# Three-product value matmuls for all eight chunk-attention heads, with split operands placed in reused `hd` tags

A Trainium2 kernel in Tile, reviewed for correctness before it was run.

## The reference

~~~python
import jax, jax.numpy as jnp
from jax import lax
import numpy as np
D_MODEL = 2048
BATCH = 1
SEQ = 256
DEPTH = 2
CHUNK = 64
LEFT_CHUNKS = 8
BAND = (LEFT_CHUNKS + 1) * CHUNK
MAX_REL = 128
N_MEM = 256
MIX_WIDTH = D_MODEL
A_WIDTH = MIX_WIDTH // 2
A_HEADS = 8
A_HEAD_DIM = A_WIDTH // A_HEADS
B_WIDTH = MIX_WIDTH // 4
B_HEADS = 4
B_DV = B_WIDTH // B_HEADS
B_DK = B_DV // 2
B_KEY_WIDTH = B_HEADS * B_DK
GATE_RANK = 16
GATE_TAU = 16.0
M_WIDTH = MIX_WIDTH // 4
M_HEADS = 4
M_HEAD_DIM = M_WIDTH // M_HEADS
IN_SPLITS = (A_WIDTH, A_WIDTH, A_WIDTH, A_WIDTH,
             B_KEY_WIDTH, B_KEY_WIDTH, B_WIDTH, B_WIDTH, GATE_RANK,
             M_WIDTH, M_WIDTH)
IN_WIDTH = sum(IN_SPLITS)
VALUE_SPLITS = (2, 6)
DEEPNORM_ALPHA = (2.0 * DEPTH) ** 0.25
DEEPNORM_BETA = (8.0 * DEPTH) ** -0.25
LN_EPS = 1e-5
RMS_EPS = 1e-6
NEG_INF = -1e30
kernel_name = "hybrid_chunk_attn_gla_mem_deepnorm"
def layer_norm(x, g, b):
    xf = x.astype(jnp.float32)
    mu = jnp.mean(xf, axis=-1, keepdims=True)
    var = jnp.mean(jnp.square(xf - mu), axis=-1, keepdims=True)
    y = (xf - mu) * lax.rsqrt(var + LN_EPS) * g.astype(jnp.float32) + b.astype(jnp.float32)
    return y.astype(x.dtype)
def chunk_band_attention(q, k, v, rel_table):
    B, S, H, Dh = q.shape
    nc = S // CHUNK
    qc = q.reshape(B, nc, CHUNK, H, Dh)
    pad = ((0, 0), (LEFT_CHUNKS * CHUNK, 0), (0, 0), (0, 0))
    kp = jnp.pad(k, pad).reshape(B, nc + LEFT_CHUNKS, CHUNK, H, Dh)
    vp = jnp.pad(v, pad).reshape(B, nc + LEFT_CHUNKS, CHUNK, H, Dh)
    k_band = jnp.concatenate([kp[:, i:i + nc] for i in range(LEFT_CHUNKS + 1)], axis=2)
    v_band = jnp.concatenate([vp[:, i:i + nc] for i in range(LEFT_CHUNKS + 1)], axis=2)
    scores = jnp.einsum('bnqhd,bnkhd->bnhqk', qc, k_band).astype(jnp.float32) * (Dh ** -0.5)
    dist = jnp.arange(CHUNK)[:, None] + LEFT_CHUNKS * CHUNK - jnp.arange(BAND)[None, :]
    rel_idx = jnp.clip(dist, -MAX_REL, MAX_REL) + MAX_REL
    bias = rel_table[:, rel_idx].astype(jnp.float32)
    key_chunk = jnp.arange(nc)[:, None] - LEFT_CHUNKS + (jnp.arange(BAND) // CHUNK)[None, :]
    valid = key_chunk >= 0
    scores = jnp.where(valid[None, :, None, None, :], scores + bias[None, None], NEG_INF)
    p = jax.nn.softmax(scores, axis=-1).astype(v.dtype)
    out = jnp.einsum('bnhqk,bnkhd->bnqhd', p, v_band)
    return out.reshape(B, S, H, Dh)
def gla_chunk_recurrence(q, k, v, log_g):
    B, S, H, DK = q.shape
    DV = v.shape[-1]
    nc = S // CHUNK
    f32 = jnp.float32
    def to_chunks(t):
        return jnp.moveaxis(t.astype(f32).reshape(B, nc, CHUNK, H, t.shape[-1]), 1, 0)
    qs = to_chunks(q * (DK ** -0.5))
    ks, vs, gs = to_chunks(k), to_chunks(v), to_chunks(log_g)
    def step(state, inp):
        qc, kc, vc, gc = inp
        b = jnp.cumsum(gc, axis=1)
        decay = jnp.exp(-jnp.abs(b[:, :, None] - b[:, None, :]))
        attn = jnp.einsum('bihd,bjhd,bijhd->bhij', qc, kc, decay)
        o_intra = jnp.einsum('bhij,bjhv->bihv', attn, vc)
        o_inter = jnp.einsum('bihd,bhdv->bihv', qc * jnp.exp(b), state)
        b_last = b[:, -1]
        k_dec = kc * jnp.exp(b_last[:, None] - b)
        new_state = jnp.exp(b_last)[..., None] * state + jnp.einsum('bjhd,bjhv->bhdv', k_dec, vc)
        return new_state, o_intra + o_inter
    state0 = jnp.zeros((B, H, DK, DV), f32)
    _, out = lax.scan(step, state0, (qs, ks, vs, gs))
    return jnp.moveaxis(out, 0, 1).reshape(B, S, H, DV)
def memory_attention(q, mk, mv):
    s = jnp.einsum('bshd,bmhd->bhsm', q, mk).astype(jnp.float32) * (q.shape[-1] ** -0.5)
    p = jax.nn.softmax(s, axis=-1).astype(mv.dtype)
    return jnp.einsum('bhsm,bmhd->bshd', p, mv)
def hybrid_layer(x, mem, w_in, rel_table, gate_w, gate_b, gla_norm_g, w_mem_kv, w_out, ln_g, ln_b):
    B, S, _ = x.shape
    h = x @ w_in
    cuts = [int(c) for c in np.cumsum(IN_SPLITS)[:-1]]
    a_q, a_k, a_v, a_z, b_q, b_k, b_v, b_z, b_lr, m_q, m_z = jnp.split(h, cuts, axis=-1)
    heads_a = lambda t: t.reshape(B, S, A_HEADS, A_HEAD_DIM)
    y_a = chunk_band_attention(heads_a(a_q), heads_a(a_k), heads_a(a_v), rel_table).reshape(B, S, A_WIDTH)
    gate_logit = (b_lr @ gate_w + gate_b).astype(jnp.float32)
    log_g = jax.nn.log_sigmoid(gate_logit) / GATE_TAU
    heads_k = lambda t: t.reshape(B, S, B_HEADS, B_DK)
    o_b = gla_chunk_recurrence(heads_k(b_q), heads_k(b_k), b_v.reshape(B, S, B_HEADS, B_DV), heads_k(log_g))
    o_b = o_b * lax.rsqrt(jnp.mean(jnp.square(o_b), axis=-1, keepdims=True) + RMS_EPS) * gla_norm_g.astype(jnp.float32)
    y_b = o_b.reshape(B, S, B_WIDTH).astype(x.dtype)
    mkv = mem @ w_mem_kv
    mk, mv = jnp.split(mkv, 2, axis=-1)
    heads_m = lambda t: t.reshape(t.shape[0], t.shape[1], M_HEADS, M_HEAD_DIM)
    y_m = memory_attention(heads_m(m_q), heads_m(mk), heads_m(mv)).reshape(B, S, M_WIDTH)
    y = jnp.concatenate([y_a * jax.nn.silu(a_z), y_b * jax.nn.silu(b_z), y_m * jax.nn.silu(m_z)], axis=-1)
    out = y @ w_out
    return layer_norm(DEEPNORM_ALPHA * x + out, ln_g, ln_b)
def setup_inputs(seed: int = 0) -> dict:
    key = jax.random.key(seed)
    ks = jax.random.split(key, 12)
    f32 = jnp.float32
    x = jax.random.normal(ks[0], (BATCH, SEQ, D_MODEL), f32)
    mem = jax.random.normal(ks[1], (N_MEM, D_MODEL), f32)[None].repeat(BATCH, axis=0) \
        + 0.1 * jax.random.normal(ks[2], (BATCH, N_MEM, D_MODEL), f32)
    col_scale = jnp.concatenate([
        jnp.full((n,), DEEPNORM_BETA if i in VALUE_SPLITS else 1.0, f32) for i, n in enumerate(IN_SPLITS)])
    w_in = jax.random.normal(ks[3], (DEPTH, D_MODEL, IN_WIDTH), f32) * (D_MODEL ** -0.5) * col_scale
    a_rel_bias = 0.1 * jax.random.normal(ks[4], (DEPTH, A_HEADS, 2 * MAX_REL + 1), f32)
    b_gate_w = jax.random.normal(ks[5], (DEPTH, GATE_RANK, B_KEY_WIDTH), f32) * (GATE_RANK ** -0.5)
    b_gate_b = 0.1 * jax.random.normal(ks[6], (DEPTH, B_KEY_WIDTH), f32)
    b_norm_g = 1.0 + 0.02 * jax.random.normal(ks[7], (DEPTH, B_DV), f32)
    kv_scale = jnp.concatenate([jnp.ones((M_WIDTH,), f32), jnp.full((M_WIDTH,), DEEPNORM_BETA, f32)])
    w_mem_kv = jax.random.normal(ks[8], (DEPTH, D_MODEL, 2 * M_WIDTH), f32) * (D_MODEL ** -0.5) * kv_scale
    w_out = jax.random.normal(ks[9], (DEPTH, MIX_WIDTH, D_MODEL), f32) * (MIX_WIDTH ** -0.5) * DEEPNORM_BETA
    ln_g = 1.0 + 0.02 * jax.random.normal(ks[10], (DEPTH, D_MODEL), f32)
    ln_b = 0.02 * jax.random.normal(ks[11], (DEPTH, D_MODEL), f32)
    return {"x": x, "mem": mem, "w_in": w_in, "a_rel_bias": a_rel_bias, "b_gate_w": b_gate_w,
            "b_gate_b": b_gate_b, "b_norm_g": b_norm_g, "w_mem_kv": w_mem_kv, "w_out": w_out,
            "ln_g": ln_g, "ln_b": ln_b}
def reference(x, mem, w_in, a_rel_bias, b_gate_w, b_gate_b, b_norm_g, w_mem_kv, w_out, ln_g, ln_b):
    h = x
    for l in range(DEPTH):
        h = hybrid_layer(h, mem, w_in[l], a_rel_bias[l], b_gate_w[l], b_gate_b[l], b_norm_g[l],
                         w_mem_kv[l], w_out[l], ln_g[l], ln_b[l])
    return h
_drawn_inputs = setup_inputs
def setup_inputs(seed=0):
    import zlib
    import numpy as np
    out = dict(_drawn_inputs(seed))
    spreads = {}
    factors = {'mem': 7.456,
     'a_rel_bias': 8.0,
     'b_gate_w': 3.844,
     'b_gate_b': 8.0,
     'b_norm_g': 8.0,
     'w_mem_kv': 6.515}
    for name, (base, spread) in spreads.items():
        noise = np.random.default_rng([zlib.crc32(name.encode()), seed]).standard_normal(out[name].shape)
        drawn = base * np.exp(spread * noise) if base else spread * noise
        out[name] = __import__('jax').numpy.asarray(drawn.astype(out[name].dtype))
    for name, factor in factors.items():
        out[name] = (out[name] * factor).astype(out[name].dtype)
    return out
~~~

## The kernel before

This version passed the check below.

Parts that the change does not touch are left out, as marked.

~~~python
import math
from contextlib import ExitStack
import concourse.bass as bass
import concourse.tile as tile
from concourse import mybir
from concourse._compat import with_exitstack
F32 = mybir.dt.float32
F32R = mybir.dt.float32r
I32 = mybir.dt.int32
U8 = mybir.dt.uint8
AF = mybir.ActivationFunctionType
ALU = mybir.AluOpType
AX = mybir.AxisListType
PE = mybir.EngineType.PE
DVE = mybir.EngineType.DVE
P = 128
D = 2048
T = 256
L = 2
CH = 64
NEG = -1e30
ALPHA = (2.0 * L) ** 0.25
LN_EPS = 1e-5
RMS_EPS = 1e-6
LEVELS = (32, 16, 8, 4, 2, 1)
WO_N = 4
G_MK, G_MV, G_BQK, G_AQ0, G_AK0, G_AQ1, G_AK1, G_MQ, G_BZ, G_AZ0, G_AZ1, G_MZ, G_WO = range(13)
AHEAD = 4000
# ... lines 29 to 35 left out
):
    nc = tc.nc
    pe, dve, act, pool, sp = nc.tensor, nc.vector, nc.scalar, nc.gpsimd, nc.sync
    ctx.enter_context(tc.manual_schedule(engines={PE, mybir.EngineType.SP, mybir.EngineType.Pool}))
    waiting, active, side, done, now, linear = [], [], [], set(), [0], []
    def tick(share=1.0):
        now[0] += share
        for e in [e for e in side if e[1] <= now[0]]:
            side.remove(e)
            after = next(e[0], None)
            if after is not None:
                side.append((e[0], now[0] + after))
            else:
                done.add(e[0])
        while True:
            while waiting and len(active) < (3 if all(g in done for g in linear) else 2):
                active.append((waiting.pop(0), 0))
            due = [e for e in active if e[1] <= now[0]]
            if not due:
                return
            active.remove(due[0])
            g = due[0][0]
            after = next(g, None)
            if after is not None:
                active.append((g, now[0] + after))
                return
            done.add(g)
    def finish(gens):
        while not all(g in done for g in gens):
            tick()
    def enter(name, bufs=1, **kw):
        return ctx.enter_context(tc.tile_pool(name=name, bufs=bufs, **kw))
# ... lines 68 to 70 left out
    wp = enter("wp", 4)
    hd = enter("hd", 1)
    tp = enter("tp", 3)
    sc = enter("sc", 8)
    sm = enter("sm", 1)
    psd = enter("psd", 2, space=bass.MemoryType.PSUM)
# ... lines 77 to 79 left out
    def nm(s):
        uid[0] += 1
        return f"{s}_{uid[0]}"
    def mm(o, l, r, start, stop):
        pe.matmul(o, l, r, start=start, stop=stop, skip_group_check=True)
    def bank():
        return psa.tile([P, 512], F32, name=nm("bk"), tag="bk")
    def scratch(shape, dtype=F32):
        return sc.tile(shape, dtype, name=nm("sc"), tag="sc")
    def small(shape, tag, bufs=1):
        return sm.tile(shape, F32, name=nm(tag), tag=tag, bufs=bufs)
    ident = cst.tile([P, P], F32, name="ident")
    lmask = cst.tile([P, 6, CH], U8, name="lmask")
    eps = cst.tile([P, 3], F32, name="eps")
    def operand():
        x = opp.tile([P, 4, 2, T], F32R, name=nm("x"), tag="x")
# ... lines 96 to 101 left out
    def load_quarter(src):
        with tc.high_priority(AHEAD):
            raw = wp.tile([P, 4, T], F32, name=nm("raw"), tag="raw")
# ... lines 105 to 108 left out
    def piece(src, n, kp=2, home=None, behind=lambda ins: ins):
        with tc.high_priority(AHEAD):
            raw = wp.tile([P, kp, n], F32, name=nm("raw"), tag="raw")
            if home is None:
                hi, lo = (wp.tile([P, kp, n], F32R, name=nm(w), tag=w) for w in ("wh", "wl"))
            else:
                hi, lo = home
            hs, ls, rs = hi, lo, raw
            if isinstance(src, list) and all(len(part.shape) == 2 for part in src):
                h = len(src)
                flat = raw.rearrange("p k n -> p (k n)")
                for i, part in enumerate(src):
# ... lines 121 to 138 left out
    def first_pieces(p, x):
# ... lines 140 to 143 left out
        raws, his, los = ([wp.tile([P, 2, 512], dt, name=nm(n), tag=n) for _ in range(2)]
                          for n, dt in (("raw", F32), ("wh", F32R), ("wl", F32R)))
        def x_part(j):
# ... lines 147 to 150 left out
            else:
                parts(x[0][:, j], x[1][:, j], xraw[:, j])
        def split(i, at):
            parts(his[i][at], los[i][at], raws[i][at])
        if p < 2:
            with tc.manual_schedule(engines={DVE, mybir.EngineType.Activation}):
# ... lines 157 to 162 left out
                for k in range(2):
                    x_part(slice(j0 + k, j0 + k + 1))
                    for i, at in enumerate(cuts[k]):
                        if i or len(cuts[k]) == 1:
                            sp.dma_start(raws[0][at], vsrc[at])
                        split(0, at)
                    sp.dma_start(raws[1][:, k].rearrange("p (h n) -> p h n", h=2), ksrc[:, k])
                    split(1, (slice(None), k))
        else:
            with tc.high_priority(AHEAD):
                x_part(slice(j0, j0 + 2))
                cuts = [(slice(None), k) for k in range(2)] if p == 2 else [slice(None)]
                for at in cuts:
                    sp.dma_start(raws[0][at], vsrc[at])
                    split(0, at)
                for h in range(2):
                    sp.dma_start(raws[1][:, :, h * 256:(h + 1) * 256], ksrc[:, :, h])
                split(1, slice(None))
        return list(zip(his, los))
    def first_memory(mv, each):
        memq = []
        accv = psd.tile([P, 2, 512], F32, name=nm("acc"), tag="acc")
        acck = psd.tile([P, 2, 512], F32, name=nm("acc"), tag="acc")
        def values_of(p, w, *kk):
            if p == 0 and kk == (0,):
                (wh, wl), (xh, xl, _) = w, memq[0]
                for cs in (slice(0, 256), slice(256, 512)):
                    for i, (a, b) in enumerate(((xh, wh), (xl, wh), (xh, wl))):
                        for t in range(2):
                            mm(accv[:, t, cs], a[:, 0, t * P:(t + 1) * P], b[:, 0, cs], i == cs.start == 0, False)
                return
            as_piece([accv[:, t] for t in range(2)], memq, w, p * 2, kk)
# ... lines 195 to 218 left out
    def as_products(o, t, xq, w, kt, kk, first=0):
        wh, wl = w
        xh, xl, _ = xq[kt // 4]
        j, ts = kt % 4, slice(t * P, (t + 1) * P)
        mm(o, xh[:, j, ts], wh[:, kk], kt == first, False)
        mm(o, xl[:, j, ts], wh[:, kk], False, False)
        mm(o, xh[:, j, ts], wl[:, kk], False, kt == 15)
    def as_piece(o, xq, w, kt0, kks=range(2)):
        wh, wl = w
        for low in range(2):
            for kk in kks:
                xh, xl, _ = xq[(kt0 + kk) // 4]
                j = (kt0 + kk) % 4
                for t in range(2):
                    ts = slice(t * P, (t + 1) * P)
                    if low:
                        mm(o[t], xh[:, j, ts], wl[:, kk], False, kt0 + kk == 15)
                    else:
                        mm(o[t], xh[:, j, ts], wh[:, kk], kt0 + kk == 0, False)
                        mm(o[t], xl[:, j, ts], wh[:, kk], False, False)
    def as_group(src, xq, n, kp=2, first=None, need={}, pinned=0):
        acc = psd.tile([P, 2, 512], F32, name=nm("acc"), tag="acc")
        for pc in range(16 // kp):
            if first is not None and pc % 2 == 0:
                xq.append(load_quarter(first[pc // 2]))
            finish(need.get(pc, ()))
# ... lines 245 to 257 left out
    def gla_inputs(l):
        gw = sm.tile([P, 256], F32R, name=nm("gw"), tag="gw")
        raw = hd.tile([48, 256], F32, name=nm("gwraw"), tag="pairs0")
# ... lines 261 to 270 left out
    def gla(gw, gb, ng, gq, gk, lrT, dg, asv, ys):
        yraw = ys[0]
        gqf = gq.rearrange("p b t -> p (b t)")
        gkf = gk.rearrange("p b t -> p (b t)")
        pairs = [hd.tile([P, 4, CH], F32, name=nm("pairs"), tag=f"pairs{par}") for par in range(2)]
        def products(kl, ql, pb):
            for t in range(2):
                for b in range(2):
                    for half in range(2):
                        for par in range(2):
                            rs = slice(par * 64, par * 64 + 64)
                            c0 = b * T + t * P + half * CH
                            mm(pb[par][half * CH:(half + 1) * CH, (t * 2 + b) * CH:(t * 2 + b + 1) * CH],
                               kl[rs, c0:c0 + CH], ql[rs, c0:c0 + CH], True, True)
        def keep(lev, pb):
            for par in range(2):
                pv = pb[par].rearrange("p (g c) -> p g c", c=CH)
                dve.copy_predicated(pairs[par], lmask[:, lev].unsqueeze(1).to_broadcast([P, 4, CH]), pv)
        eye = scratch([P, CH])
        dve.tensor_tensor(eye, ident[:, :CH], ident[:, CH:], op=ALU.add)
# ... lines 291 to 294 left out
        yield 4
        pl = bank()
        for b in range(2):
            mm(pl[:, b * T:(b + 1) * T].rearrange("p (t a j) -> p t a j", t=2, j=32), gw[:, b * P:(b + 1) * P],
               lrT.rearrange("p a (t j) -> p t a j", t=2), True, True)
        xx = scratch([P, 512])
        for b in range(2):
            act.activation(xx[:, b * T:(b + 1) * T], pl[:, b * T:(b + 1) * T], AF.Identity, bias=gb[:, b:b + 1])
        na = scratch([P, 512])
        dve.scalar_tensor_tensor(na, xx, -1.0, xx, op0=ALU.mult, op1=ALU.min)
# ... lines 305 to 307 left out
        b_ = hd.tile([P, 512], F32, name=nm("b"), tag="gb_")
# ... lines 309 to 312 left out
        bc = b_.rearrange("p (g c) -> p g c", c=CH)
        def decayed(s, home=None):
            kl, ql = (scratch([P, 512]) for _ in range(2)) if home is None else home
            bm = b_.rearrange("p (g c) -> p g c", c=2 * s)
            dve.tensor_tensor(ql.rearrange("p (g c) -> p g c", c=2 * s), bm,
# ... lines 318 to 333 left out
        qe = hd.tile([P, 512], F32, name=nm("qe"), tag="qe")
        dve.tensor_tensor(qe, gqf, eb, op=ALU.mult)
        kd = scratch([P, 512])
        dve.tensor_tensor(kd.rearrange("p (g c) -> p g c", c=CH),
# ... lines 338 to 340 left out
        kdT = hd.tile([P, 4, P], F32, name=nm("kdT"), tag="st")
# ... lines 342 to 345 left out
        def neighbours():
# ... lines 347 to 357 left out
            home = drm.tile([P, 16], F32, name=nm("home"), tag="home16")
            pool.dma_start(home, sums)
            near = near.rearrange("p (r c) -> p r c", r=2)
            def reads():
                for h in range(4):
                    pool.dma_start(back[h * 32:(h + 1) * 32].rearrange("p (d g) -> p d g", d=4),
                                   home[:, h * 4:h * 4 + 4].rearrange("(d j) g -> j d g", d=4))
                yield 2
                parts_of = back.rearrange("p (r i b t) -> p i r b t", r=2, i=2, b=2)
                dve.tensor_tensor(near.rearrange("p r (t b) -> p r b t", t=2), parts_of[:, 0], parts_of[:, 1], op=ALU.add)
            side.append((reads(), now[0] + 2))
            return near
        def levels(which):
            pb = [[bank() for _ in range(2)] for _ in which[::2]]
            halves = [[p[:, i % 2 * 256:i % 2 * 256 + 256] for p in pb[i // 2]] for i in range(len(which))]
            for lev, half in zip(which, halves):
                products(*decay[lev], half)
            return halves
# ... lines 376 to 385 left out
        for t in range(2):
            for b in range(2):
                for half in range(2 - t):
                    rs = slice(half * 64, half * 64 + 64)
                    for par in range(2):
                        h, g = 2 * b + par, b * 2 + t
                        mm(kv[half][par * 64:par * 64 + 64, (t * 2 + b) * P:(t * 2 + b + 1) * P],
                           kdT[rs, par * 2:par * 2 + 2].rearrange("p a (j g) -> p g (a j)", g=4)[:, g],
                           asv[rs, t, 16 + h * P:16 + (h + 1) * P], True, True)
        keep(4, halves[0])
        for par in range(2):
            dve.copy_predicated(pairs[par], lmask[:, 5].unsqueeze(1).to_broadcast([P, 4, CH]),
                                near[:, par].unsqueeze(2).to_broadcast([P, 4, CH]))
        st = hd.tile([P, 3, 2, P], F32, name=nm("st"), tag="st")
        for c in range(3):
            t = c // 2
            src = kv[c % 2].rearrange("p (g c) -> p g c", c=P)[:, t * 2:t * 2 + 2]
            if c == 0:
                dve.tensor_copy(st[:, 0], src)
            else:
                for b in range(2):
                    dve.scalar_tensor_tensor(st[:, c, b], st[:, c - 1, b], elast[:, b * 4 + c:b * 4 + c + 1],
                                             src[:, b], op0=ALU.mult, op1=ALU.add)
        yield 4
        on = [yraw[:, 2 * par:2 * par + 2].rearrange("p c (g d) -> p (c g) d", d=P) for par in range(2)]
        ms = small([P, 8], "ms")
        sq = scratch([P, P])
        po = [bank() for _ in range(2)]
        far = [bank() for _ in range(2)]
        at = [slice(i * CH, (i + 1) * CH) for i in range(2)]
        for t in range(2):
            for b in range(2):
                g = t * 2 + b
                for half in range(2):
                    for par in range(2):
                        h = 2 * b + par
                        mm(po[half][at[par], g * P:(g + 1) * P], pairs[par][at[half], g],
                           asv[at[half], t, 16 + h * P:16 + (h + 1) * P], g == 0, False)
        for odd, even in ((1, 2), (3, None)):
            for b in range(2):
                for c in (odd, even):
                    if c is not None:
                        for par in range(2):
                            g = (c // 2) * 2 + b
                            half = c % 2
                            o = (po[half] if half == par else far[par])[at[half], g * P:(g + 1) * P]
                            first = half != par and b == 0 and c < 3
                            if g == c == 3:
                                o, first = far[par][:CH, :P], par == 0
                            mm(o, qe[at[par], b * T + c * CH:b * T + (c + 1) * CH], st[at[par], c - 1, b], first, True)
        for par in range(2):
            for half in range(2):
                act.copy(on[par][at[half]], po[half][at[par]].rearrange("p (g c) -> p g c", c=P))
            half = 1 - par
            gs = slice(0, 3) if half else slice(2, 4)
            for r, o in ((on[par][at[half], gs], far[par][at[half]].rearrange("p (g c) -> p g c", c=P)[:, gs]),
                         (on[par][CH:, 3], far[par][:CH, :P])):
                dve.tensor_tensor(r, r, o, op=ALU.add)
            for g in range(4):
                act.activation(sq, on[par][:, g], AF.Square, scale=1.0 / math.sqrt(P),
                               accum_out=ms[:, par * 4 + g:par * 4 + g + 1])
        yield 2
        rr = small([P, 8], "rr")
        rsqrt(rr, ms, 8, 1)
        for par in range(2):
            dve.tensor_tensor(on[par], on[par], rr[:, par * 4:par * 4 + 4].unsqueeze(2).to_broadcast([P, 4, P]), op=ALU.mult)
    def gla_gate(acc, yraw):
        accv = acc.rearrange("p t (b r d) -> p r t b d", b=2, r=2)
        for par in range(2):
            sz = scratch([P, 2, 2, P])
            act.activation(sz, accv[:, par], AF.Silu)
            on = yraw[:, 2 * par:2 * par + 2].rearrange("p t (b d) -> p t b d", d=P)
            dve.tensor_tensor(on, on, sz, op=ALU.mult)
    def gla_turned(yraw, ng, y):
        yT = []
        for par in range(2):
            yT.append(hd.tile([P, 4, P], F32, name=nm("yT"), tag=("gq", "gk")[par]))
            turned(P, (yT[par], yraw[:, 2 * par:2 * par + 2].rearrange("p t d -> p (t d)")))
            yield 2 + 8 * par
        for par in range(2):
            for t in range(2):
                for b in range(2):
                    hi, lo = (x.rearrange("p k (t a j) -> p k t a j", t=2, j=32)[:, b * 2 + par, t] for x in y[:2])
                    src = yT[par].rearrange("p a (t b j) -> p t b a j", t=2, j=32)[:, t, b]
                    placed_here(act.activation(hi, src, AF.Copy, scale=ng[:, 0:1]))
                    placed_here(dve.scalar_tensor_tensor(lo, src, ng[:, 0:1], hi.bitcast(F32), op0=ALU.mult, op1=ALU.subtract))
            yield 1
    def gated(zT, yraw, heads, y):
        while not all(h in done for h in heads):
            yield 1
        for j in range(0, 4, 2):
            gz = scratch([P, 2, T])
            for t in range(2):
                z, o, r = (zT[:, t].rearrange("p a (k j) -> p k a j", j=32)[:, j:j + 2],
                           *(x[:, :, t * P:(t + 1) * P].rearrange("p k (a j) -> p k a j", j=32) for x in (gz, yraw[:, j:j + 2])))
                placed_here(dve.tensor_tensor(o, z, r, op=ALU.mult))
            parts(y[0][:, j:j + 2], y[1][:, j:j + 2], gz, placed_here)
    def placed(raw, place):
        if place is not None:
            for t in range(2):
                place(raw[:, t].rearrange("p a (g j) -> p g a j", j=32),
                      lambda x: x[:, :, t * P:(t + 1) * P].rearrange("p g (a j) -> p g a j", j=32))
        return
        yield
    def turned(n, *todo, order="p b (g j) -> p g b j"):
        homes = []
        for _, src in todo:
            blocks = scratch([P, 4, n])
            dve.transpose(blocks.rearrange(order, j=32), src.rearrange("p (g b j) -> p g b j", b=4, j=32))
            homes.append(drm.tile([P, 4, n], F32, name=nm("home"), tag=f"home{n}"))
            pool.dma_start(homes[-1], blocks)
        def reads():
            for (dst, _), home in zip(todo, homes):
                for b in range(4):
                    pool.dma_start(dst[b * 32:(b + 1) * 32], home[:, b].rearrange("(a i) n -> i a n", a=4))
            return
            yield
        side.append((reads(), now[0] + 2))
    SCALE = P ** -0.5
    def a_head(h, load_bias, bias, q, k, asv, y):
        pb = bank()
        pv = pb.rearrange("p (a j) -> p a j", j=32)
        mm(pv[:, 0:4], q[:, 0:128], k[:, 0:4], True, True)
        mm(pv[:, 4:12], q[:, 128:256], k, True, True)
        s = scratch([P, 384])
        dve.scalar_tensor_tensor(s, pb[:, :384], SCALE, bias[h], op0=ALU.mult, op1=ALU.add)
        mx = small([P, 2], "mx", 4)
        zs = small([P, 2], "zs", 4)
        own = (slice(0, 128), slice(128, 384))
        for t in range(2):
            dve.tensor_reduce(mx[:, t:t + 1], s[:, own[t]], AX.X, ALU.max, negate=True)
        for t in range(2):
            act.activation(s[:, own[t]], s[:, own[t]], AF.Exp, bias=mx[:, t:t + 1], accum_out=zs[:, t:t + 1])
        dve.reciprocal(zs, zs)
        for t in range(2):
            dve.tensor_scalar(s[:, own[t]], s[:, own[t]], zs[:, t:t + 1], None, op0=ALU.mult)
        pT = tp.tile([P, 4, 96], F32, name=nm("pT"), tag="pT")
        turned(96, (pT, s))
        v0 = 528 + h * P
        pv = pT.rearrange("p a (g j) -> p g a j", j=32)
        made = []
        def split():
            for n, src in ((256, pv[:, 0:2]), (P, asv[:, 0, v0:v0 + P])):
                both = hd.tile([P, 2 * n], F32R, name=nm("sc"), tag=(("gq", "gk") if n == 256 else ("pairs0", "pairs1"))[h % 2])
                made.append((both[:, :n], both[:, n:]))
                hi, lo = (x.rearrange("p (t a j) -> p t a j", t=2, j=32) if n == 256 else x for x in made[-1])
                parts(hi, lo, src, placed_here)
            return
            yield
        three = h in (0, 1, 7)
        if three:
            side.append((split(), now[0] + (7 if h else 9)))
        yield 9
        if h < 4:
            load_bias(h + 4)
        po = bank()
        if three:
            while not made:
                yield 1
            (ph, pl), (vh, vl) = made
            mm(po[:, :256], vh, ph, True, False)
            mm(po[:, :256], vl, ph, False, False)
            mm(po[:, :256], vh, pl, False, False)
        else:
            mm(po[:, :256].rearrange("p (t a j) -> p t a j", t=2, j=32), asv[:, 0, v0:v0 + P], pv[:, 0:2], True, False)
        mm(po[:, P:256].rearrange("p (a j) -> p a j", j=32), asv[:, 1, v0:v0 + P], pv[:, 2], False, True)
        act.copy(y, po[:, :256])
        yield 2
    def m_head(h, q, mk, mv, y, laid):
        while not all(g in done for g in laid):
            yield 1
        pb = bank()
        for t in range(2):
            o = pb[:, t * 256:(t + 1) * 256]
            qh, ql = (x[:, h, t * P:(t + 1) * P] for x in q)
            kh, kl = (x[:, h] for x in mk)
            mm(o, qh, kh, True, False)
            mm(o, ql, kh, False, False)
            mm(o, qh, kl, False, True)
        mx = small([P, 2], "mx", 4)
        zs = small([P, 2], "zs", 4)
        dve.tensor_reduce(mx, pb.rearrange("p (t m) -> p t m", t=2), AX.X, ALU.max, negate=True)
        dve.tensor_scalar(mx, mx, SCALE, None, op0=ALU.mult)
        s = scratch([P, 2, 256])
        for t in range(2):
            act.activation(s[:, t], pb[:, t * 256:(t + 1) * 256], AF.Exp, bias=mx[:, t:t + 1], scale=SCALE, accum_out=zs[:, t:t + 1])
        dve.reciprocal(zs, zs)
        for t in range(2):
            dve.tensor_scalar(s[:, t], s[:, t], zs[:, t:t + 1], None, op0=ALU.mult)
        pT = hd.tile([P, 4, 128], F32, name=nm("pT"), tag="qe" if h % 2 else "gb_")
        turned(128, (pT, s.rearrange("p t m -> p (t m)")))
        yield 10
        ph, pl = scratch([P, 2, 256], F32R), scratch([P, 2, 256], F32R)
        for t in range(2):
            parts(*(x.rearrange("p m (t a j) -> p t m a j", t=2, j=32)[:, t] for x in (ph, pl)),
                  pT.rearrange("p a (t m j) -> p t m a j", t=2, j=32)[:, t], placed_here)
        yield 2
        po = bank()
        for m in range(2):
            vh, vl = (x[:, m, h * P:(h + 1) * P] for x in mv)
            mm(po[:, 0:256], vh, ph[:, m], m == 0, False)
            mm(po[:, 0:256], vl, ph[:, m], False, False)
            mm(po[:, 0:256], vh, pl[:, m], False, m == 1)
        act.copy(y, po[:, :256])
        yield 2
    def landed(x, xT, q, gT):
        hi, lo, _ = x
        xv = xT.rearrange("p t a (k j) -> p k t a j", j=32)
        for j in range(0, 4, 2):
            y = scratch([P, 2, T])
            for jj in range(2):
                kt = q * 4 + j + jj
                src, g, b = xv[:, j + jj], gT[:, kt:kt + 1], gT[:, 16 + kt:17 + kt]
                o = y[:, jj].rearrange("p (t a j) -> p t a j", t=2, j=32)
                if jj == 0:
                    placed_here(act.activation(o, src, AF.Identity, bias=b, scale=g))
                else:
                    placed_here(dve.tensor_scalar(o, src, g, b, op0=ALU.mult, op1=ALU.add))
            parts(hi[:, j:j + 2], lo[:, j:j + 2], y, placed_here)
            yield 1
    def transposed(xq, gbT):
        raw, gT = gbT
        pt = bank()
        pe.transpose(pt[:, :P], raw, ident)
        dve.tensor_copy(gT, pt[:, :32])
        for q in range(1):
            x = operand()
            hi, lo, _ = x
            xq.append(x)
            for j in range(0, 4, 2):
                pt = bank()
                y = scratch([P, 2, T])
                for jj in range(2):
                    kt = q * 4 + j + jj
                    for t in range(2):
                        pe.transpose(pt[:, jj * T + t * P:jj * T + (t + 1) * P], res[:, t, kt * P:(kt + 1) * P], ident)
                with tc.high_priority(AHEAD // 4):
                    for jj in range(2):
                        kt = q * 4 + j + jj
                        src, g, b = pt[:, jj * T:(jj + 1) * T], gT[:, kt:kt + 1], gT[:, 16 + kt:17 + kt]
                        if jj == 0:
                            act.activation(y[:, jj], src, AF.Identity, bias=b, scale=g)
                        else:
                            dve.tensor_scalar(y[:, jj], src, g, b, op0=ALU.mult, op1=ALU.add)
                    parts(hi[:, j:j + 2], lo[:, j:j + 2], y)
                yield 1
    def restored(gb):
        for n in range(WO_N):
            for t in range(2):
                r = res[:, t, columns(n)]
# ... lines 636 to 664 left out
    def norm_columns(l):
        raw = hd.tile([P, P], F32, name=nm("gbrow"), tag="pairs0")
# ... lines 667 to 669 left out
        return raw, hd.tile([P, 32], F32, name=nm("gbT"), tag="pairs1")
    def norm_rows(l, rows):
        for i in range(2):
            cs = slice(i * 1024, (i + 1) * 1024)
            raw, hi, lo, both = (hd.tile([P, 1024], F32R if j else F32, name=nm("gbrow"), tag="qk", bufs=4)
# ... lines 675 to 680 left out
            for at in (0, 4):
                pool.dma_start(both[at:at + 2], hi[:2])
                pool.dma_start(both[at + 2:at + 4], lo[:2])
            rows.append(both)
    def norm_last(accs, rest, stats, gb, rows, more):
        n = WO_N - 1
        mvt, rstd = [], []
        nparts = hd.tile([P, P], F32R, name="nparts", tag="qe")
        nt = sm.tile([P, 2, 4], F32R, name="nt1", tag="nt1")
# ... lines 690 to 705 left out
        def scales_and_rows():
            t = 1
            dve.bn_aggr(mvt[t], stats[:, t])
            both = small([P, 4], "rs_u1")
            half, quarter, v, r = (both[:, i:i + 1] for i in range(4))
            act.activation(half, mvt[t][:, 1:2], AF.Sqrt, bias=eps[:, 2:3], scale=0.25)
            dve.tensor_scalar(quarter, mvt[t][:, 1:2], LN_EPS, 0.25, op0=ALU.add, op1=ALU.mult)
# ... lines 713 to 723 left out
        def offsets(i, o):
            mm(o, nparts[:8], rows[i // 2][:8, i % 2 * 512:i % 2 * 512 + 512], False, True)
        def store(t, cs, queue=sp):
            queue.dma_start(out[t * P:(t + 1) * P, cs], res[:, t, cs])
# ... lines 728 to 732 left out
        with tc.manual_schedule(engines={DVE, mybir.EngineType.Activation}):
# ... lines 734 to 739 left out
            with tc.high_priority(AHEAD):
# ... lines 741 to 743 left out
                o = [psd.tile([P, 2, 512], F32, name=nm("acc"), tag="acc")[:, 0], bank(), bank()]
                for i in (1, 2, 0):
                    mm(o[i], ident, res[:, 1, columns(i)], True, False)
                r = res[:, 1, n * 512 + 256:n * 512 + 512]
                dve.tensor_tensor(r, r, rest, op=ALU.add)
# ... lines 749 to 767 left out
    for _ in range(9):
        mm(idle[:, :P], zeros, zeros, True, True)
    res = per.tile([P, 2, D], F32, name="res")
    early = res.rearrange("p t d -> p (t d)").rearrange("p (q j t) -> p q j t", q=4, t=T)
# ... lines 772 to 774 left out
    for l in range(L):
# ... lines 776 to 779 left out
        def laid_out(acc, raw, place, later=9):
            raw = raw.rearrange("p (t a) n -> p t a n", t=2) if raw.shape[2] == P else raw.rearrange("p (t a) (b n) -> p t (a b) n", t=2, n=P)
            turned(P, *((raw[:, t], acc[:, t]) for t in range(2)))
            gen = placed(raw, place)
            side.append((gen, now[0] + (6 if place is None else later)))
            return [gen]
        mk = [per.tile([P, 4, T], F32R, name=nm("mk"), tag=f"mk{i}") for i in range(2)]
        mv = [per.tile([P, 2, 512], F32R, name=nm("mv"), tag=f"mv{i}") for i in range(2)]
        xq = []
        if l == 0:
            def each(p):
                if p in (2, 4, 6, 7):
                    xq.append(resident_quarter(len(xq), xT[len(xq)]))
            raw = hd.tile([P, 4, T], F32, name=nm("qk"), tag="qk", bufs=4)
            laid_out(first_memory(mv, each), raw, lambda src, at: parts(at(mk[0]), at(mk[1]), src, placed_here))
        else:
# ... lines 796 to 799 left out
            def rest():
                for q, xT in turns.items():
                    xq.append(operand())
                    yield from landed(xq[q], xT, q, gbT[1])
            side.append((rest(), now[0] + 6))
            raw = hd.tile([P, 4, T], F32, name=nm("qk"), tag="qk", bufs=4)
            mkey = staged(G_MK, memq, raw, lambda src, at: parts(at(mk[0]), at(mk[1]), src, placed_here), 12)
            finish(gens[:1])
        gq = hd.tile([P, 2, T], F32, name=nm("gq"), tag="gq")
        gk = hd.tile([P, 2, T], F32, name=nm("gk"), tag="gk")
        raw = hd.tile([P, 4, T], F32, name=nm("qk"), tag="qk", bufs=4)
        def place(src, at):
            placed_here(act.mul(at(gq), src[:, :2], 0.125))
            placed_here(dve.tensor_copy(at(gk), src[:, 2:]))
        acc = as_group(halves(G_BQK), xq, 512, pinned=0 if l else 1)
        early_gens = laid_out(acc, raw, place)
# ... lines 816 to 823 left out
        if l == 0:
            sp.dma_start(ident, ident_d)
            lm = wp.tile([P, 6, CH], I32, name="lm", tag="raw")
            sp.dma_start(lm, lmask_d)
            dve.tensor_copy(lmask, lm)
        asv = per.tile([P, 2, 1552], F32, name=nm("asv"), tag="asv")
        def values(c0, n):
            src = [[w388[l, j, pc].rearrange("p (k n) -> p k n", k=2)[:, :, max(c0 - j * 388, 0):min(c0 + n - j * 388, 388)]
                    for j in range(c0 // 388, (c0 + n - 1) // 388 + 1)] for pc in range(8)]
            acc = as_group(src, xq, n)
            act.copy(asv[:, :, c0:c0 + n], acc[:, :, :n])
        lr = hd.tile([P, 2, P], F32R, name=nm("lr"), tag="qe")
        pool.memset(lr.bitcast(F32), 0.0)
        values(0, 512)
        for i in (0, 32):
            act.copy(lr[:, :, i:i + 16], asv[:, :, :16])
        dve.tensor_tensor(lr[:, :, 16:32], asv[:, :, :16], lr[:, :, :16].bitcast(F32), op=ALU.subtract)
        lrT = sm.tile([P, 4, 64], F32R, name=nm("lrT"), tag="lrT")
        pool.memset(lrT[64:].bitcast(F32), 0.0)
        blocks = scratch([P, 2, 64])
        dve.transpose(blocks.rearrange("p b (t j) -> p t b j", j=32), lr[:, :, :64].bitcast(F32).rearrange("p t (b j) -> p t b j", j=32))
        home = drm.tile([P, 2, 64], F32, name=nm("home"), tag="home64")
        pool.dma_start(home, blocks)
        def gate_reads(lrT=lrT, home=home):
            for b in range(2):
                pool.dma_start(lrT[b * 32:(b + 1) * 32].bitcast(F32), home[:, b].rearrange("(a i) n -> i a n", a=4))
            return
            yield
        side.append((gate_reads(), now[0] + 1))
        values(512, 264)
        def load_res(i):
# ... lines 855 to 857 left out
        def load_bias(h):
            bias[h] = hd.tile([P, 384], F32, name=nm("bias"), tag="bias", bufs=4)
# ... lines 860 to 864 left out
        yraw = [per.tile([P, 4, T], F32, name=nm("yr"), tag=f"yr{i}") for i in range(4)]
        finish(early_gens)
        gens = [[gla(*gp, gq, gk, lrT, dg, asv, yraw)]]
        waiting.extend(gens[0])
        linear[:] = gens[0]
        def staged_queries():
            q = []
            def place(src, at):
                if not q:
                    q.extend(hd.tile([P, 4, T], F32R, name=nm("mq"), tag="qk", bufs=4) for _ in range(2))
                parts(at(q[0]), at(q[1]), src, placed_here)
            return q, staged(G_MQ, xq, yraw[3], place)
        for half in range(2):
            q, k = (hd.tile([P, 4, T], F32, name=nm("qk"), tag="qk", bufs=4) for _ in range(2))
# ... lines 879 to 892 left out
            kv = k.rearrange("p x y -> p (x y)").rearrange("p (ta g j) -> p g ta j", g=4, j=32)
            gens.append([a_head(half * 4 + h, load_bias, bias, q[:, h], kv[:, h], asv, yraw[1 + half][:, h]) for h in range(4)])
            waiting.extend(gens[-1])
        gens.append([m_head(h, mq[0], mk, mv, yraw[3][:, h], mq[1]) for h in range(4)])
# ... lines 897 to 901 left out
        gens[0] = [gla_turned(yraw[0], gp[2], yq[0])]
        side.append((gens[0][0], now[0]))
        need = {}
        for i, g in ((1, G_AZ0), (2, G_AZ1), (3, G_MZ)):
            acc = as_group(halves(g), xq, 512)
            yq.append(operand())
            zT = hd.tile([P, 2, 4, P], F32, name=nm("zT"), tag="qk", bufs=4)
# ... lines 909 to 912 left out
            need[i * 2] = [gated(zT, yraw[i], gens[i], yq[i])]
            side.extend((x, now[0] + 10) for x in need[i * 2])
        finish(gens[0])
        last = l == L - 1
        stats = small([P, 2, 2 * WO_N, 6], "stats")
        gb = []
        def load_norm(n):
            for dst, src in zip(gb[n], (ln_g, ln_b)):
                pool.dma_start(dst, src[l:l + 1, columns(n)].to_broadcast([P, 512]))
        rows = []
        if last:
            side.append((norm_rows(l, rows), now[0] + 10))
        for n in range(WO_N):
            if last:
# ... lines 927 to 929 left out
            if last and n == WO_N - 1:
                accs = [psd.tile([P, 2, 512], F32, name=nm("acc"), tag="acc")[:, 0], bank()]
                rest = bank()[:, :256]
                both = [operand()[2].rearrange("p (h k) n -> p h k n", h=2),
                        per.tile([P, 2, 2, 512], F32R, name=nm("late"), tag="asv")]
                homes = {pc: (x[:, 0], x[:, 1]) for pc, x in zip((2, 3), both)}
                for i, pc in enumerate((4, 5)):
                    homes[pc] = [per.tile([P, 2, 512], F32R, name=nm("late"), tag=f"yr{2 * i + k}") for k in range(2)]
                ws = [piece(src[pc], 512, 2, homes.get(pc)) for pc in range(8)]
                def products(o, t, kts, cs=slice(0, 512), first=0):
                    for kt in kts:
# ... lines 941 to 952 left out
            accs = {n: psd.tile([P, 2, 512], F32, name=nm("acc"), tag="acc") for n in ((0, 1) if n == 1 else (n,))}
# ... lines 954 to 965 left out
        if not last:
            for n in range(WO_N):
                both = per.tile([P, 2, 512], F32, name=nm("gb"), tag=f"yr{n}")
                gb.append((both[:, 0], both[:, 1]))
                load_norm(n)
            norm_between(stats)
            gbT = norm_columns(l)
            turns = {}
            for q in range(1, 4):
                turns[q] = hd.tile([P, 2, 4, P], F32, name=nm("xT"), tag="qk", bufs=4)
# ... lines 976 to 1033 left out
def kernel(**inputs):
    import concourse.bacc as bacc
    from concourse.bass_utils import run_bass_kernel_spmd
    arrays = _layout(inputs)
    nc = bacc.Bacc("TRN2", target_bir_lowering=False, num_devices=1)
    args = [
        nc.dram_tensor(n, a.shape, mybir.dt.from_np(a.dtype), kind="ExternalInput").ap()
        for n, a in arrays.items()
    ]
    args.append(nc.dram_tensor("out", (T, D), F32, kind="ExternalOutput").ap())
    with tile.TileContext(nc, schedule_with_timeline_sim=True) as tc:
        hybrid_trunk_kernel(tc, *args)
    r = run_bass_kernel_spmd(nc, [arrays], core_ids=[0])
    return r.results[0]["out"].reshape(1, T, D)
~~~

## The change

Heads 0, 1 and 7 already formed the first key block's value product from float32r high and low parts, while heads 2 to 6 used a plain fp32 matmul. The change gives all eight heads the three-product form. The split probabilities and values go into `hd` slots that the recurrence has finished with: `gq`, `gk`, `gb_`, `qe`, `pairs0`, `pairs1`, and `st` as one 768-column tile. Neighbouring heads get different homes, so the split of one head can overlap the matmuls of another.

~~~diff
--- before.py
+++ after.py
@@ -524,31 +524,32 @@
         v0 = 528 + h * P
         pv = pT.rearrange("p a (g j) -> p g a j", j=32)
         made = []
         def split():
-            for n, src in ((256, pv[:, 0:2]), (P, asv[:, 0, v0:v0 + P])):
-                both = hd.tile([P, 2 * n], F32R, name=nm("sc"), tag=(("gq", "gk") if n == 256 else ("pairs0", "pairs1"))[h % 2])
-                made.append((both[:, :n], both[:, n:]))
+            if len(homes) == 1:
+                both = hd.tile([P, 768], F32R, name=nm("sc"), tag=homes[0])
+                both = both[:, :512], both[:, 512:]
+            else:
+                both = [hd.tile([P, 2 * n], F32R, name=nm("sc"), tag=home) for n, home in zip((256, P), homes)]
+            for n, x, src in zip((256, P), both, (pv[:, 0:2], asv[:, 0, v0:v0 + P])):
+                made.append((x[:, :n], x[:, n:]))
                 hi, lo = (x.rearrange("p (t a j) -> p t a j", t=2, j=32) if n == 256 else x for x in made[-1])
                 parts(hi, lo, src, placed_here)
             return
             yield
-        three = h in (0, 1, 7)
-        if three:
-            side.append((split(), now[0] + (7 if h else 9)))
+        homes = (("gq", "pairs0"), ("gk", "pairs1"), ("st",), ("gb_", "pairs0"),
+                 ("qe", "pairs1"), ("st",), ("gb_", "pairs0"), ("gk", "pairs1"))[h]
+        side.append((split(), now[0] + (7 if h else 9)))
         yield 9
         if h < 4:
             load_bias(h + 4)
         po = bank()
-        if three:
-            while not made:
-                yield 1
-            (ph, pl), (vh, vl) = made
-            mm(po[:, :256], vh, ph, True, False)
-            mm(po[:, :256], vl, ph, False, False)
-            mm(po[:, :256], vh, pl, False, False)
-        else:
-            mm(po[:, :256].rearrange("p (t a j) -> p t a j", t=2, j=32), asv[:, 0, v0:v0 + P], pv[:, 0:2], True, False)
+        while not made:
+            yield 1
+        (ph, pl), (vh, vl) = made
+        mm(po[:, :256], vh, ph, True, False)
+        mm(po[:, :256], vl, ph, False, False)
+        mm(po[:, :256], vh, pl, False, False)
         mm(po[:, P:256].rearrange("p (a j) -> p a j", j=32), asv[:, 1, v0:v0 + P], pv[:, 2], False, True)
         act.copy(y, po[:, :256])
         yield 2
     def m_head(h, q, mk, mv, y, laid):
~~~

## The check

The check is the build for the chip, then a run in the instruction-level simulator with its race detector on. The run must end, and the outputs must be finite and agree with the reference within bounds. The ways it can end:

A. it passes
B. a data race: two accesses to the same memory (SBUF, PSUM or DRAM) that nothing orders, a PSUM bank conflict among them
C. a semaphore race: a wait that different increments can meet, or an increment or clear that is not ordered with a wait and can change what the wait sees
D. deadlock or hang: instructions wait on each other for ever, whether the build finds the cycle, the simulator stops, or the run times out
E. NaN or inf turns up in an output or on the way
F. wrong values: finite, but they differ from the reference by more than the check allows
G. a read of memory that was never written or still holds another tile's data, or an access out of bounds
H. the build refuses the kernel: no space, an operand or instruction that the hardware rules do not allow, or a check of the builder such as low-precision accumulation
I. the chip stops the program with an error

## The review, before the run

The main risk is slot reuse. Each of these tags has one slot, and a new tile waits for every accessor of the old one. PE, SP and Pool issue in code order. A cycle is therefore possible when a tile is first written while the previous owner still has accessors later in the code.

**Sizes.**
- `st` already holds `[P, 3, 2, P]`, which is 768 words, equal to the new `[P, 768]`.
- `gb_`, `qe` and `gk` hold 512 words, equal to `2 * 256`.
- `pairs0` and `pairs1` hold `[P, 4, CH]`, which is 256 words, equal to `2 * P`.
- No tag grows, so SBUF use is unchanged.

**Indices.** In the single-home case, `both[:, :512]` gives two 256-column halves and `both[:, 512:]` gives two 128-column halves. The `zip` pairs them with `pv[:, 0:2]` and the `asv` slice in the right order. `homes` is assigned before `split()` can run. `made` holds both pairs once the generator has run, because nothing yields between the appends.

**Trace timing.** `split()` runs from `side` at +7 (+9 for head 0), ahead of the active step at +9. `while not made` should then add no tick for heads 2 to 6, so the other generators keep their order.

**Recurrence against heads.**
- Head 0 already reused `pairs0`, and its matmuls could not precede the recurrence's reads of `pairs` on in-order PE without a cycle.
- The earlier version built, so the segment with `mm(po[half]...)` comes before head 0's value matmuls.
- That same segment holds the last reads of `st` and `qe`; `b_` and `kdT` are read earlier.
- Head 1 starts only when the recurrence or head 0 has finished, because the limit is 2 until `linear` is done. All later heads therefore find `st`, `gb_` and `qe` fully read in code order.

**Head against head.** From head 1 the homes repeat with period three: a `pairs1` set, `st`, a `pairs0` set. The active limit is three, and heads take equal time (9 + 2 ticks). Head h+3 starts after head h in effect, and writes its split 7 ticks later still. Pairs 2/5, 3/6, 1/4 and 4/7 do not overlap.

**Head against memory head.** This deserves the least trust. `m_head` takes `tag="qe" if h % 2 else "gb_"`.
- Head 6 holds `gb_` from t6+7 to about t6+9. Memory head 0 first writes its `pT` at its start +2 and reads it at +10.
- The order goes wrong only if memory head 0 starts within about 5 ticks of head 6.
- Head 0's longer delay suggests the recurrence ends near head 0's end, so heads 1, 2, 3 start together, then 4, 5, 6, then 7 and memory heads 0 and 1.
- Memory head 0 then starts about 10 ticks after head 6: the split is at +7, the matmuls at +9 and the `pT` write at +12.
- It may also wait for `laid`, which only moves it later. Hidden yields leave some doubt.
- Head 4 (`qe`) is finished well before memory head 1 writes.

**Unchanged neighbours.** Head 7 against `gla_turned` on `gk` is as before. `gbrow` and `gbT` in `pairs0`/`pairs1`, and the next layer's `gwraw` and `lr`, come after the heads are gathered through `need`.

**PSUM.** `po` starts with one `start=True` matmul over 256 columns. The others accumulate, and the last fp32 matmul adds on `P:256`, whose bits are set. This matches the earlier path of heads 0, 1 and 7. `po` is one bank tile as before.

**Layout.** `ph` is filled through `p (t a j) -> p t a j`, so contiguous `ph` has the column order of the old rearranged `po`.

**Numerics.** Dropping only the low×low product is what the projections and heads 0, 1 and 7 already do. No new rounding class appears.

**Races and uninitialised reads.** Tile generates every semaphore. Both halves of each split are fully written before the matmuls that read them.

Chances: A 0.79, B 0.02, C 0.01, D 0.11, E 0.01, F 0.02, G 0.01, H 0.02, I 0.01.

Forecast: A.

## The result

The version passed the check.

## An earlier try

An earlier version of this change deadlocked:

~~~text
DeadlockException: Deadlock detected!
Tile sc_591_3263 (needed by I-3265, InstTensorCopy from kernel.py::100) is waiting for a slot of tag 'gk' of pool 'hd' (bufs=1); all of that tag's slots are held by yT_522_2921.
Tile wh_629_3451 (needed by I-3455, InstTensorCopy from kernel.py::100) is waiting for a slot of tag 'wh' of pool 'wp' (bufs=4); all of that tag's slots are held by wh_610_3337, wh_613_3356, wh_620_3399, wh_625_3424.
Tile raw_666_3599 (needed by I-3602, InstDMACopy from kernel.py::130) is waiting for a slot of tag 'raw' of pool 'wp' (bufs=4); all of that tag's slots are held by raw_628_3450, raw_632_3477, raw_642_3518, raw_652_3559.
Tile x_557_3084 (needed by I-3377, InstTensorCopy from kernel.py::100) is waiting for a slot of tag 'x' of pool 'opp' (bufs=5); all of that tag's slots are held by x_29_269, x_43_354, x_503_2836, x_57_427, x_64_459.
If the tiles on a line above must be live at the same time, raise bufs= for their tag or give some of them another tag.
  line 1045, in kernel: with tile.TileContext(nc, schedule_with_timeline_sim=True) as tc:
~~~

From that version to this one:

~~~diff
--- before.py
+++ after.py
@@ -533,19 +533,19 @@
             for n, x, src in zip((256, P), both, (pv[:, 0:2], asv[:, 0, v0:v0 + P])):
                 made.append((x[:, :n], x[:, n:]))
                 hi, lo = (x.rearrange("p (t a j) -> p t a j", t=2, j=32) if n == 256 else x for x in made[-1])
                 parts(hi, lo, src, placed_here)
             return
             yield
         homes = (("gq", "pairs0"), ("gk", "pairs1"), ("st",), ("gb_", "pairs0"),
                  ("qe", "pairs1"), ("st",), ("gb_", "pairs0"), ("gk", "pairs1"))[h]
         side.append((split(), now[0] + (7 if h else 9)))
-        yield 11 if 2 <= h < 7 else 9
+        yield 9
         if h < 4:
             load_bias(h + 4)
         po = bank()
         while not made:
             yield 1
         (ph, pl), (vh, vl) = made
         mm(po[:, :256], vh, ph, True, False)
         mm(po[:, :256], vl, ph, False, False)
         mm(po[:, :256], vh, pl, False, False)
~~~

## Which parts matter

Each of these was run through the same check:

- the change without its part at lines 528 to 530 (from `for n, src in ((256, pv[:, 0:2]), (P, asv[:, 0, v0:v0 + P])):`) of the kernel before: passed the check

## Why

**Tick order, and `gk`.** The place that decides is the reuse of `gk` by head 7 and by `gla_turned`, whose second `yT` takes `("gq", "gk")[par]`. Which one comes first in the code depends on the tick schedule. The change keeps that schedule: `side.append((split(), now[0] + (7 if h else 9)))` is due no later than `yield 9`. `tick` serves `side` before `active`, and `split()` ends without a yield. So `while not made` finds both pairs and adds no tick, and head 7 keeps the trace position it had in the kernel before.

The earlier try shows the slip. It differed by one line, `yield 11 if 2 <= h < 7 else 9`, and deadlocked. In code order the holder comes first: `yT_522_2921` is numbered before `sc_591_3263`, which is first written by I-3265. In `split()` only heads 1 and 7 use `gk`. Head 1 starts before any lengthened yield, so the waiter is head 7's split, now late.

It waits for `yT` to be released, which needs every accessor of `yT`. The last readers of that `yT` follow the long yield of `yield 2 + 8 * par`. The likely cycle is that the split fell between `yT`'s first write and those readers, which are kept behind it. The body of `placed_here` is left out, so that last link is an inference. The waits on `wh`, `raw` and `x` belong to instructions numbered after I-3265, so they fit work stalled behind the split.

**Recurrence tags (`st`, `gb_`, `qe`, `pairs0`).** PE runs in code order. The kernel before already gave head 0 `pairs0` and built, so the recurrence's `po` and `far` matmuls stand before head 0's value matmuls. They include the last reads of `st` and `qe`; `b_` and `kdT` are read earlier. Heads 2 to 6 are later still. A recurrence read of `st` traced after head 2's matmuls would give a cycle on PE (not run).

**Which homes are used.** The run without lines 528 to 530 kept the old parity choice, `gq`/`gk` and `pairs0`/`pairs1`, for all eight heads, and passed. So, with this tick schedule, the pass does not depend on the new table of homes, and heads two apart can share a slot. Whether the table saves time is not shown.

**Memory heads.** Memory heads write `pT` into `"qe" if h % 2 else "gb_"`, tags that heads 3, 4 and 6 now also use. The pass shows that no cycle arises. How many ticks of margin remain is not settled.

**Sizes and slices.** `st` already held `[P, 3, 2, P]`, which is 768 words, equal to `[P, 768]`. The cut `both[:, :512], both[:, 512:]` gives 2 × 256 and 2 × 128 columns, as `zip((256, P), ...)` expects.

**PSUM and values.** `mm(po[:, :256], vh, ph, True, False)` alone starts the group; the next two products and the second key block add. The Trainium skill, "PSUM — Partial Sum Buffer", states that a starting matmul clears the written bits of its whole bank in the quadrants it writes, and overwrites the columns it writes. A second start on these 256 columns would therefore lose the first product (not run). Only the low-by-low product is dropped, as in heads 0, 1 and 7 before.

## On a chip

The simulator pass does not show the speed of the three-product form on a chip, nor how a chip's float32r products compare with the check's bounds; nothing shown covers either. The deadlock over slots is settled when the kernel is built, as the earlier try's `DeadlockException` at the `TileContext` line shows.

## The review in hindsight

The forecast was right, and the step that decided it is under trace timing: "`while not made` should then add no tick for heads 2 to 6, so the other generators keep their order." The earlier try confirms its weight, since two more ticks in those heads deadlocked the build.

There is one real flaw of emphasis. The review gave least trust to heads against memory heads. It closed the `gk` pair, rightly, with "Head 7 against `gla_turned` on `gk` is as before", but without tying that to the tick count it had worked out. That pair is where the earlier try failed.

The argument that "the homes repeat with period three" is right, but this schedule asks for less: the run with the old parity homes, where heads two apart share slots, passed. The margin for memory head 0 rested on estimated start ticks, and no run shows it.

## What to carry to other kernels

Where generators are interleaved by ticks and share one-slot tags, a delay is part of the correctness argument. After any change of a yield, find each tag with more than one owner and check in which order the owners are first written in the code, and, where an owner's last accessor comes after the next owner's first write, whether something keeps that accessor behind the write. Here the added `side` work was due no later than the next step and ended without a yield, so it added no tick, though its own tiles still needed that check; two extra ticks in some heads made the difference between a passing build and a deadlock over `gk`.
